# A change to a kernel

A Trainium2 kernel in raw Bass. Each change is traced through the code before it is run; then its result is given, and at the end why.

## The inputs

From the reference program:

~~~python
D_MODEL = 2048
BATCH = 1
SEQ = 256
DEPTH = 1
DEC_BATCH = 8
DEC_SEQ = 1
PAST_LEN = 2048
PAGE_SIZE = 128
POOL_WIDTH = D_MODEL // 2
POOL_WINDOWS = (2, 4, 8, 16)
N_POOL_GROUPS = len(POOL_WINDOWS)
POOL_GROUP = POOL_WIDTH // N_POOL_GROUPS
POOL_HIST = max(POOL_WINDOWS) - 1
CONV_WIDTH = D_MODEL // 2
CONV_K = 3
CONV_HIST = CONV_K - 1
D_FF = 4 * D_MODEL
IN_WIDTH = POOL_WIDTH + 3 * CONV_WIDTH + 2 * D_MODEL
N_ADA = 6
ALPHA = (2 * DEPTH) ** 0.25
BETA = (8 * DEPTH) ** -0.25
LN_EPS = 1e-5
kernel_name = "gated_pool_shortconv_deepnorm_adaln_step"
_drawn_inputs = setup_inputs
def setup_inputs(seed: int = 0) -> dict:
    key = jax.random.key(seed)
    ks = jax.random.split(key, 32)
    f32 = jnp.float32
    def nrm(k, shape, s):
        return jax.random.normal(k, shape, f32) * s
    d = {}
    d["x_prompt"] = nrm(ks[0], (BATCH, SEQ, D_MODEL), 1.0)
    d["x_sample"] = nrm(ks[1], (DEC_BATCH, DEC_SEQ, D_MODEL), 1.0)
    d["state_pool"] = nrm(ks[2], (DEPTH, DEC_BATCH, POOL_HIST, POOL_WIDTH), 1.0)
    d["state_conv"] = nrm(ks[3], (DEPTH, DEC_BATCH, CONV_HIST, CONV_WIDTH), 1.0)
    d["c_prompt"] = nrm(ks[4], (BATCH, D_MODEL), 1.0)
    d["c_sample"] = nrm(ks[5], (DEC_BATCH, D_MODEL), 1.0)
    d["w_ada"] = nrm(ks[6], (DEPTH, D_MODEL, N_ADA * D_MODEL), 0.3 * D_MODEL ** -0.5)
    d["b_ada"] = nrm(ks[7], (DEPTH, N_ADA * D_MODEL), 0.02)
    d["w_in"] = nrm(ks[8], (DEPTH, D_MODEL, IN_WIDTH), D_MODEL ** -0.5)
    d["pool_grp_w"] = nrm(ks[9], (DEPTH, N_POOL_GROUPS, POOL_GROUP, POOL_GROUP), POOL_GROUP ** -0.5)
    d["pool_scale"] = 1.0 + nrm(ks[10], (DEPTH, POOL_WIDTH), 0.1)
    d["conv_w"] = nrm(ks[11], (DEPTH, CONV_K, CONV_WIDTH), CONV_K ** -0.5)
    d["w_pool_up"] = nrm(ks[12], (DEPTH, POOL_WIDTH, D_MODEL), POOL_WIDTH ** -0.5)
    d["w_conv_up"] = nrm(ks[13], (DEPTH, CONV_WIDTH, D_MODEL), CONV_WIDTH ** -0.5)
    d["w_o"] = nrm(ks[14], (DEPTH, D_MODEL, D_MODEL), BETA * D_MODEL ** -0.5)
    d["ln1_g"] = 1.0 + nrm(ks[15], (DEPTH, D_MODEL), 0.05)
    d["ln1_b"] = nrm(ks[16], (DEPTH, D_MODEL), 0.02)
    d["w_ff1"] = nrm(ks[17], (DEPTH, D_MODEL, D_FF), D_MODEL ** -0.5)
    d["b_ff1"] = nrm(ks[18], (DEPTH, D_FF), 0.02)
    d["w_ff2"] = nrm(ks[19], (DEPTH, D_FF, D_MODEL), BETA * D_FF ** -0.5)
    d["b_ff2"] = nrm(ks[20], (DEPTH, D_MODEL), 0.02)
    d["ln2_g"] = 1.0 + nrm(ks[21], (DEPTH, D_MODEL), 0.05)
    d["ln2_b"] = nrm(ks[22], (DEPTH, D_MODEL), 0.02)
    return d
def setup_inputs(seed=0):
    import zlib
    import numpy as np
    out = dict(_drawn_inputs(seed))
    spreads = {}
    factors = {'pool_scale': 7.652, 'ln1_b': 2.88, 'b_ff1': 8.0, 'b_ff2': 8.0, 'ln2_b': 2.831}
    for name, (base, spread) in spreads.items():
        noise = np.random.default_rng([zlib.crc32(name.encode()), seed]).standard_normal(out[name].shape)
        drawn = base * np.exp(spread * noise) if base else spread * noise
        out[name] = __import__('jax').numpy.asarray(drawn.astype(out[name].dtype))
    for name, factor in factors.items():
        out[name] = (out[name] * factor).astype(out[name].dtype)
    return out
~~~

## The kernel

This version passes the check below. Parts that the changes do not touch are left out, as marked.

~~~python
from contextlib import ExitStack
import concourse.bass as bass
from concourse import mybir
F32 = mybir.dt.float32
F32R = mybir.dt.float32r
ALU = mybir.AluOpType
ACT = mybir.ActivationFunctionType
ds = bass.ds
P = 128
D = 2048
PROMPT = 256
NS = 8
TOK = PROMPT + NS
SEQS = 1 + NS
NT = D // P
PT = NT // 2
# ... lines 17 to 23 left out
KC = 4
UC = 512
MT = UC // P
US = KC * UC
# ... lines 28 to 30 left out
AR = 2
ADA_UNITS = D // P // KC
# ... lines 33 to 36 left out
U_UP = U_GRP + 4
U_WO = U_UP + 16
U_FF = U_WO + 16
# ... lines 40 to 43 left out
A_LAST = 14
A_UP = 18
A_WO = 21
GROUP = 3
G_LAST = 8
G_UP = 10
G_WO = 11
G_ALL = 12
# ... lines 52 to 54 left out
V_ALL = 272
VECTORS = ((V_BFF1, 4 * NT, "b_ff1"), (V_PSCALE, PT, "pool_scale"), (V_CONV, TAPS * PT, "conv_w"),
           (V_G1, NT, "ln1_g"), (V_B1, NT, "ln1_b"), (V_BADA, 6 * NT, "b_ada"),
# ... lines 58 to 63 stand in the diff
C_FIX = C_SEL + GROUP * SEQS
C_HIST = C_FIX + 64
C_ALL = C_HIST + 4 * NS
# ... lines 67 to 70 left out
def build_layer(nc, a, o):
    with ExitStack() as ctx:
        def sb(name, shape, dt=F32):
            return ctx.enter_context(nc.sbuf_tensor(name, shape, dt))
# ... lines 75 to 78 left out
        def sem(name):
            return ctx.enter_context(nc.semaphore(name))
# ... lines 81 to 84 left out
        ada_raw = sb("ada_raw", [P, AR, US])
        X = sb("X", [P, NT, TOK])
        at_u = here()
        Uf = sb("Uf", [P, 2 * NT, TOK])
# ... lines 89 to 93 left out
        PB = sb("PB", [P, 2 * NT, TOK])
        H = overlay("H", [P, 2 * NT, TOK], F32R, at_p)
        G = sb("G", [P, 2 * NT, TOK])
# ... lines 97 to 99 left out
        ada_row = sb("ada_row", [P, UC])
        cst = sb("cst", [P, C_ALL])
        hist_sum = sb("hist_sum", [P, PT, NS])
# ... lines 103 to 105 left out
        hist = Uf[:, 24:32, :].rearrange("p t n -> p (t n)")
        x_rows = Uf[:, 8:24, :].rearrange("p t n -> p (t n)")[:, 0:2 * D].rearrange("p (k n) -> p k n", k=2)
        x_sample = overlay("x_sample", [P, D], F32, at_w + US * 4)[0:NS, :]
        first_ada = [w[:, :, :].rearrange("p t n -> p (t n)")[:, 0:ADA_UNITS * US]
                     .rearrange("p (u c n) -> p u c n", u=ADA_UNITS, c=KC) for w in (PB, G)]
# ... lines 111 to 122 stand in the diff
        ps_ada = ctx.enter_context(nc.psum_tensor("ps_ada", [P, 512], F32))
        ps_adat = ctx.enter_context(nc.psum_tensor("ps_adat", [P, 512], F32))
        ps_a = ctx.enter_context(nc.psum_tensor("ps_a", [P, 512], F32))
        ps_b = ctx.enter_context(nc.psum_tensor("ps_b", [P, 512], F32))
# ... lines 127 to 132 stand in the diff
        unit_split = sem("unit_split")
        first_rows = sem("first_rows")
        part_done = sem("part_done")
        psum_free = sem("psum_free")
        ada_used = sem("ada_used")
        row_copied = sem("row_copied")
        adat_ready = sem("adat_ready")
        ada_ready = sem("ada_ready")
        c_t_psum, c_t_ready = sem("c_t_psum"), sem("c_t_ready")
        vec_psum, vec_ready = sem("vec_psum"), sem("vec_ready")
        hist_psum, hist_ready = sem("hist_psum"), sem("hist_ready")
        x_psum, x_ready = sem("x_psum"), sem("x_ready")
        zeroed = sem("zeroed")
        u_ready = sem("u_ready")
        z_ready, proj_ready = sem("z_ready"), sem("proj_ready")
        state_psum, state_staged = sem("state_psum"), sem("state_staged")
        gates_ready, sig_ready, x_scaled = sem("gates_ready"), sem("sig_ready"), sem("x_scaled")
        pooled_ready, yp_ready, yc_ready, mixed_ready = (
            sem("pooled_ready"), sem("yp_ready"), sem("yc_ready"), sem("mixed_ready"))
        avg_ready, ln_in, ln_mean, ln_d, ln_sq, ln_sums, ln_moment, ln_var, ln_std, ln_norm = (
            sem("avg_ready"), sem("ln_in"), sem("ln_mean"), sem("ln_d"), sem("ln_sq"), sem("ln_sums"),
            sem("ln_moment"), sem("ln_var"), sem("ln_std"), sem("ln_norm"))
        u2_coef, u2_hi_ready, u2_ready, res_ready, sum_zeroed = (
            sem("u2_coef"), sem("u2_hi_ready"), sem("u2_ready"), sem("res_ready"), sem("sum_zeroed"))
        r_ready, h_hi_ready, h_ready = sem("r_ready"), sem("h_hi_ready"), sem("h_ready")
        y_tiles, y_tail, y_psum, y_by_act, y_by_dve = (
            sem("y_tiles"), sem("y_tail"), sem("y_psum"), sem("y_by_act"), sem("y_by_dve"))
        state_out, stage_out, y_out = sem("state_out"), sem("stage_out"), sem("y_out")
        def rows(w):
            return w.rearrange("(u c p) n -> u p c n", c=KC, p=P)
        w_ada, w_in, w_pu, w_cu, w_o, w_ff1, w_ff2 = (
# ... lines 164 to 169 stand in the diff
        by_act = [(0, 2), (1, 2), (2, 1), (2, 2), (3, 1), (3, 2)]
        def wait_y_copied(eng, c, t):
            if (c, t) in by_dve:
# ... lines 173 to 179 left out
        def split_slot_free(n):
            return (n + 1) * MT
        def done(n, m=MT - 1):
# ... lines 183 to 188 stand in the diff
        @block.sync
        def _(sp):
            def load_main(s, n, src, size=US):
                sp.wait_ge(unit_split, slot_free(n))
                chunks = size // src.shape[-1]
                dst = raw[:, s, 0:size].rearrange("p (c n) -> p c n", c=chunks)
                sp.dma_start(dst, src).then_inc(raw_landed[s], 16)
            def load_ada(b, u, col):
# ... lines 197 to 202 stand in the diff
                src = (src.rearrange("k (r n) -> (k r) n", n=P) if len(src.shape) == 2
                       else src.rearrange("(r n) -> r n", n=P))
                sp.dma_start(ada_row[r:r + rows_, c * P:(c + 1) * P], src).then_inc(vec_landed, 16)
            sp.dma_start(raw[0:SEQS - NS, 3, :], a["c_prompt"]).then_inc(c_landed, 16)
            sp.dma_start(raw[SEQS - NS:SEQS, 3, :], a["c_sample"]).then_inc(c_landed, 16)
            sp.dma_start(cst[:, :], a["cst"]).then_inc(c_landed, 16)
            for u in range(ADA_UNITS):
                sp.dma_start(first_ada[0][:, u], w_ada[u][:, :, SH1 * P:SH1 * P + UC]).then_inc(first_landed[u], 16)
                for at, n, name in VECTORS[3 * u:3 * u + 3]:
                    load_rows(at, n, name)
            xp = a["x_prompt"][0].rearrange("(t p) n -> t p n", p=P)
            for t in range(2):
                sp.dma_start(x_rows[:, t, 0:UC], xp[t][:, 0:UC]).then_inc(x_landed, 16)
            sp.dma_start(x_sample, a["x_sample"][:, 0, :]).then_inc(x_landed, 16)
            for u in range(ADA_UNITS):
                sp.dma_start(first_ada[1][:, u], w_ada[u][:, :, SC1 * P:SC1 * P + UC]).then_inc(
                    first_landed[ADA_UNITS + u], 16)
            for t in range(2):
                sp.dma_start(x_rows[:, t, UC:D], xp[t][:, UC:D]).then_inc(rest_landed, 16)
            sp.wait_ge(c_t_psum, 1)
            with sp.Fori(0, 3) as q:
                with sp.Fori(0, 4) as i:
# ... lines 225 to 261 stand in the diff
                wait_y_copied(sp, c, t)
                if t < 2:
                    sp.dma_start(yp[t][:, cols], raw[:, t, cols]).then_inc(y_out, 16)
                else:
                    sp.dma_start(o["y_sample"][:, 0, cols], raw[0:NS, t, cols]).then_inc(y_out, 16)
            sp.wait_ge(y_out, 12 * 16)
        @block.gpsimd
        def _(pool):
# ... lines 270 to 316 left out
            pool.wait_ge(part_done, done(U_WO - 1))
            nc.gpsimd.memset(sum_x, 0.0).then_inc(sum_zeroed, 1)
# ... lines 319 to 337 stand in the diff
            xs = X[:, :, PROMPT:TOK]
            g_tt(xs, G[:, 0:NT, PROMPT:TOK], res_scale.unsqueeze(2).to_broadcast([P, NT, NS]), ALU.mult)
            pool.drain()
            g_tt(xs, xs, res_bias[:, :, 1:SEQS], ALU.add)
            pool.drain().then_inc(res_ready, 1)
            pool.wait_ge(part_done, done(U_FF + 3 * 32 + 15))
            nc.gpsimd.memset(sum_x, 0.0).then_inc(sum_zeroed, 1)
            pool.wait_ge(ln_norm, U2_ALL + 4)
            for t in range(12, 16):
                last = g_ts(X[:, t, :], G[:, t, :], vec[:, V_G2 + t:V_G2 + t + 1], vec[:, V_B2 + t:V_B2 + t + 1],
                            ALU.mult, ALU.add)
            last.then_inc(y_tail, 1)
        @block.scalar
        def _(act):
            def hi_part(s, nth, n, size=US):
                act.wait_ge(raw_landed[s], landed(nth))
                act.wait_ge(part_done, split_slot_free(n))
                nc.scalar.activation(w_hi[:, s % HL, 0:size], raw[:, s, 0:size], ACT.Copy).then_inc(hi_ready, 1)
            def copy_row(g, b):
                if isinstance(b, int) and b < 2:
                    act.wait_ge(first_rows, b + 1)
                else:
                    act.wait_ge(ada_used, (b - 1) * ADA_UNITS + AR)
                if isinstance(b, int) and b == 0:
                    act.wait_ge(vec_psum, 1)
                else:
                    act.wait_ge(adat_ready, g)
                nc.scalar.copy(ada_row[:, :], ps_ada[:, :]).then_inc(row_copied, 1)
# ... lines 366 to 390 left out
            def sigmoid(t, n, count):
                act.wait_ge(gates_ready, count)
# ... lines 393 to 398 left out
            hi_part(1, 16, U_GRP + 1, GW)
            sigmoid(28, 4, 5).then_inc(sig_ready, 1)
            for j in range(1, 4):
                hi_part((j + 1) % RAW, 16 + (j + 1) // 4, U_GRP + j + 1, GW if j < 3 else US)
# ... lines 403 to 406 left out
            def hi_up(n, turn=False):
                for j in range(4):
# ... lines 409 to 432 stand in the diff
            def squares_at(l, j):
                if j == 1:
# ... lines 435 to 438 left out
            def std(l):
                act.drain()
                act.wait_ge(ln_var, l + 1)
                nc.scalar.activation(rstd, var, ACT.Sqrt).then_inc(ln_std, 1)
            for j in range(4):
                hi_part((j + 1) % RAW, 24 + (j + 1) // 4, 12 + U_WO + j + 1)
# ... lines 445 to 447 left out
            hi_part(1, 25, U_FF + 1)
            def scale_u2(t):
                nc.scalar.activation(Uf[:, t + t // 4 * 4 + 4, 0:PROMPT], G[:, t, 0:PROMPT], ACT.Identity,
                                     bias=ada[:, SH2 + t, 0:1], scale=ada[:, SC2 + t, 0:1])
            for t in range(KC):
                act.wait_ge(ln_norm, t + 1)
                scale_u2(t)
# ... lines 455 to 462 stand in the diff
                act.drain()
                nc.scalar.copy(U[:, 8 * c:8 * c + 4, :], Uf[:, 8 * c + 4:8 * c + 8, :]).then_inc(u2_hi_ready, 1)
            def square(b, i):
                act.wait_ge(r_ready, b)
                r = PB[:, H_LO + 4 * i:H_LO + 4 * i + 4, :]
# ... lines 468 to 478 stand in the diff
                        if not last or i < 3 or j == 0:
                            hi_part((j + 3) % RAW, q * 8 + 29 + i + (j + 3) // 4, q * 32 + U_FF + 19 + 4 * i + j)
                        if last and i == 2 and j == 3:
# ... lines 482 to 488 stand in the diff
            std(1)
            for c in range(3):
                act.wait_ge(ln_norm, U2_ALL + c + 1)
                for t in range(4 * c, 4 * c + 4):
                    last = nc.scalar.activation(X[:, t, :], G[:, t, :], ACT.Identity,
                                                bias=vec[:, V_B2 + t:V_B2 + t + 1], scale=vec[:, V_G2 + t:V_G2 + t + 1])
                last.then_inc(y_tiles, 1)
            for c, t in by_act:
# ... lines 497 to 499 left out
                nc.scalar.copy(raw[0:n, t, c * UC:(c + 1) * UC], y_bank[k % len(y_bank)][0:n, :]).then_inc(y_by_act, 1)
        @block.vector
        def _(dve):
            tt, ts, stt, cp = (nc.vector.tensor_tensor, nc.vector.tensor_scalar,
                               nc.vector.scalar_tensor_tensor, nc.vector.tensor_copy)
            def lo_part(s, n, size=US):
                dve.wait_ge(hi_ready, n + 1)
                tt(w_lo[:, s % HL, 0:size], raw[:, s, 0:size], w_hi[:, s % HL, 0:size].bitcast(F32),
                   ALU.subtract).then_inc(unit_split, 1)
            def take_ada(g, *tiles):
                dve.wait_ge(adat_ready, g + 1)
                w = len(tiles) * SEQS
                src = ps_adat[:, 0:MT * w].rearrange("p (t s) -> p t s", t=MT)
                for k, tile in enumerate(tiles):
                    at = w - SEQS * (k + 1)
                    bias = vec[:, ds(tile + V_BADA, MT)].unsqueeze(2).to_broadcast([P, MT, SEQS])
                    r = tt(ada[:, ds(tile, MT), :], src[:, :, at:at + SEQS], bias, ALU.add)
                r.then_inc(ada_ready, 1)
# ... lines 518 to 535 left out
            def split_u(q):
                hi4, lo4 = ds(q * 8, KC), ds(q * 8 + KC, KC)
                split(U[:, hi4, :], U[:, lo4, :], Uf[:, lo4, :]).then_inc(u_ready, 1)
# ... lines 539 to 542 left out
            cp(c_t[:, :, C_AT:C_AT + SEQS], ps_adat[:, 0:NT * SEQS].rearrange("p (t s) -> p t s", t=NT)).then_inc(c_t_ready, 1)
            dve.wait_ge(vec_psum, 1)
            cp(vec[:, :], ps_a[:, 0:V_ALL]).then_inc(vec_ready, 1)
# ... lines 546 to 602 left out
            def in_block(q, i, steady=True, first=False):
                for j in range(4):
                    last = not steady and i == 3 and j == 3
                    lo_part((j + 1) % RAW, q * 16 + 4 * i + j + 1, GW if last else US)
                    for m in range(MT):
                        t = 16 * i + 4 * j + m
                        dst = PB[:, t, :] if t < 32 else G[:, t - 32, :]
                        dve.wait_ge(part_done, done(q * 16 + 4 * i + j, m))
                        if first:
                            cp(dst, bank[m][:, 0:TOK]).then_inc(psum_free, 1)
# ... lines 613 to 637 left out
            for g in range(4):
                dve.wait_ge(part_done, done(U_GRP + g))
# ... lines 640 to 645 left out
                if g % 2:
                    hi4 = slice(POOL_HI + 2 * g - 2, POOL_HI + 2 * g + 2)
                    lo4 = slice(POOL_LO + 2 * g - 2, POOL_LO + 2 * g + 2)
                    split(U[:, hi4, :], U[:, lo4, :], Uf[:, lo4, :]).then_inc(yp_ready, 1)
            nc.vector.memset(ones, 1.0 / D).then_inc(avg_ready, 1)
            dve.wait_ge(sig_ready, 1)
            def up_block(n):
                for j in range(4):
# ... lines 654 to 656 left out
                    for m in range(MT):
                        dve.wait_ge(part_done, done(n * 4 + U_UP + j, m))
# ... lines 659 to 663 left out
                split(H[:, ds(n * 4 + MIX_HI, MT), :], M[:, ds(n * 4, MT), :], lo).then_inc(mixed_ready, 1)
# ... lines 665 to 669 left out
            def add_gated(n, x0, gate):
                dve.drain()
                for m in range(MT):
                    dve.wait_ge(part_done, done(n, m))
# ... lines 674 to 676 left out
                    tt(small[:, m, :], bank[m][:, PROMPT:TOK], gt[:, 1:SEQS], ALU.mult).then_inc(psum_free, 1)
# ... lines 678 to 695 left out
            def early_norm(l, j):
                if j == 0:
                    dve.wait_ge(ln_mean, 2 * l + 1)
# ... lines 699 to 707 left out
                if j == 2:
# ... lines 709 to 714 left out
                    tt(G[:, NT, :], G[:, NT, :], G[:, NT + 1, :], ALU.add).then_inc(ln_sums, 1)
            def last_gated(n, gate):
                dve.drain()
                for m in range(MT):
                    t = NT - MT + m
                    gt = ada[:, gate + t, :]
                    dve.wait_ge(part_done, done(n, m))
                    tt(small[:, m, :], bank[m][:, PROMPT:TOK], gt[:, 1:SEQS], ALU.mult)
                    stt(G[:, t, 0:PROMPT], bank[m][:, 0:PROMPT], gt[:, 0:1], G[:, t, 0:PROMPT],
                        ALU.mult, ALU.add).then_inc(psum_free, 1)
                    dve.drain()
                    tt(G[:, t, PROMPT:TOK], G[:, t, PROMPT:TOK], small[:, m, :], ALU.add).then_inc(ln_d, 1)
                    if m in (1, 2):
                        dve.drain()
                        r = tt(last_sum, last_sum if m == 2 else G[:, t - 1, :], G[:, t, :], ALU.add)
                r.then_inc(ln_in, 1)
            def norm(l):
                sq = G[:, 2 * NT - MT:2 * NT, :]
                for k in (0, 2):
# ... lines 734 to 740 stand in the diff
                dve.wait_ge(ln_moment, l + 1)
                stt(var, ps_b[:, 0:TOK], EPS, off_sq, ALU.add, ALU.subtract).then_inc(ln_var, 1)
            def finish_rstd(l):
                dve.wait_ge(ln_std, l + 1)
                nc.vector.reciprocal(rstd, rstd)
                dve.drain()
            def less_off(t, n, cols):
                w = cols.stop - cols.start
                tt(G[:, t:t + n, cols], G[:, t:t + n, cols], off[:, cols].unsqueeze(1).to_broadcast([P, n, w]),
                   ALU.subtract)
            def normalise(t, n, cols):
                w = cols.stop - cols.start
                dve.drain()
                return tt(G[:, t:t + n, cols], G[:, t:t + n, cols],
                          rstd[:, cols].unsqueeze(1).to_broadcast([P, n, w]), ALU.mult)
            with dve.Fori(0, 3) as n:
                for j in range(4):
# ... lines 758 to 764 stand in the diff
                early_norm(0, j)
            last_gated(15 + U_WO, GA1)
            prompt, sample, every = slice(0, PROMPT), slice(PROMPT, TOK), slice(0, TOK)
            def sample_u2():
                normalise(0, NT, sample)
                dve.drain()
                s = Uf[:, :, :].rearrange("p (c e) n -> p c e n", e=2 * KC)[:, :, KC:2 * KC, PROMPT:TOK]
                g = G[:, 0:NT, PROMPT:TOK].rearrange("p (c e) n -> p c e n", e=KC)
                sc, sh = (ada[:, v:v + NT, 1:SEQS].rearrange("p (c e) n -> p c e n", e=KC) for v in (SC2, SH2))
# ... lines 774 to 776 left out
            def lo_u2(c, t, n):
                dve.wait_ge(u2_hi_ready, c)
                hi = t + t // KC * KC
                tt(U[:, hi + KC:hi + KC + n, :], Uf[:, hi + KC:hi + KC + n, :], U[:, hi:hi + n, :].bitcast(F32),
                   ALU.subtract).then_inc(u2_ready, 1)
            norm(0)
            less_off(0, 1, prompt)
# ... lines 784 to 789 stand in the diff
                    less_off(t, 1, prompt)
                normalise(t, 1, prompt).then_inc(ln_norm, 1)
                if t:
                    lo_u2(t, t - 1, 1)
# ... lines 794 to 810 stand in the diff
                            for m in range(MT):
                                t = 4 * i + m
                                dve.wait_ge(part_done, done(q * 32 + U_FF + 4 * i + 3, m))
                                bias = vec[:, ds(q * 16 + V_BFF1 + t, 1)]
                                r = ts(PB[:, H_LO + t, :], bank[m][:, 0:TOK], bias, 0.0, ALU.add, ALU.max)
                                r.then_inc(psum_free, 1)
# ... lines 817 to 823 stand in the diff
                        if j == 2:
                            if last and i == 3:
                                last_gated(q * 32 + U_FF + 31, GA2)
                            else:
                                add_gated(q * 32 + U_FF + 19 + 4 * i, 4 * i, GA2)
                            if last and i < 3:
                                sum_in(1, 4 * i)
                            if last and i == 2:
                                early_total()
                        if not last or i < 3 or j == 0:
                            lo_part((j + 3) % RAW, q * 32 + U_FF + 19 + 4 * i + j)
                        if last:
                            if i == 2 and j >= 2:
# ... lines 837 to 843 stand in the diff
            less_off(0, 4, every)
            finish_rstd(1)
            for c in range(4):
                if c:
                    less_off(4 * c, 4, every)
                normalise(4 * c, 4, every).then_inc(ln_norm, 1)
            for c, t in by_dve:
                k = 3 * c + t
                dve.wait_ge(y_psum, k + 1)
                cp(raw[:, t, c * UC:(c + 1) * UC], y_bank[k % len(y_bank)][:, :]).then_inc(y_by_dve, 1)
        @block.tensor
        def _(pe):
            mm = nc.tensor.matmul
# ... lines 857 to 866 left out
            def unit(j, n, t0, hi, lo, first=True, last=True, early=None):
                pe.wait_ge(unit_split, split_done(n))
                for m in range(MT):
# ... lines 870 to 876 left out
                    r.then_inc(part_done, 1)
            def four_chunks(u, w, at=C_AT, first=True, last=True):
                for j in range(KC):
                    r = mm(ps_ada[32 * j:32 * j + 32, :], c_t[:, KC * u + j, ds(at, 32)], w[:, j, :],
                           start=first and u == 0, stop=last and u == ADA_UNITS - 1)
                return r
# ... lines 883 to 894 left out
            def first_block(b, between={}):
                if b:
                    pe.wait_ge(row_copied, b)
                for u in range(ADA_UNITS):
                    pe.wait_ge(first_landed[ADA_UNITS * b + u], 16)
                    r = four_chunks(u, first_ada[b][:, u])
                    if u == ADA_UNITS - 1:
# ... lines 902 to 904 left out
            def ada_unit(b, u, g, at, first, last):
                pe.wait_ge(ada_landed[u % AR], ((b - 2) * 2 + u // AR + 1) * 16)
# ... lines 907 to 912 stand in the diff
                    pe.wait_ge(ada_ready, g)
                w = blocks * SEQS
                for m in range(MT):
                    r = mm(ps_adat[:, w * m:w * (m + 1)], ada_row[:, m * P:(m + 1) * P],
                           cst[:, C_SEL:C_SEL + w], start=True, stop=True)
                r.then_inc(adat_ready, 1)
            pe.sem_inc(part_done, HL * MT)
            pe.sem_inc(ada_used, AR)
            pe.wait_ge(c_landed, 3 * 16)
            for t in range(NT):
                r = nc.tensor.transpose(ps_adat[:, SEQS * t:SEQS * (t + 1)], raw[0:SEQS, 3, t * P:(t + 1) * P],
# ... lines 924 to 943 left out
            ada_turn(0)
            first_block(1)
            ada_turn(1)
# ... lines 947 to 951 left out
                unit(j, q * 16 + i * 4 + j, q * 64 + i * 16 + 4 * j, (U, q * 8), (U, q * 8 + KC))
            with pe.Fori(0, 3) as q:
# ... lines 954 to 960 stand in the diff
            pe.wait_ge(u_ready, 4)
# ... lines 962 to 968 stand in the diff
            for g in range(4):
                pe.wait_ge(unit_split, split_done(U_GRP + g))
                for m in range(2):
# ... lines 972 to 977 left out
                    r.then_inc(part_done, MT // 2)
            pe.wait_ge(proj_ready, 1)
            for t in range(PT):
                b, cols = (ps_a, ps_b)[t // 4], slice(t % 4 * P, t % 4 * P + P)
                nc.tensor.transpose(b[0:HIST + NS, cols], PB[:, Z + t, PROMPT - HIST:TOK], ident)
                r = mm(b[V_AT:V_AT + CH + NS, cols], PB[:, CC + t, PROMPT - CH:TOK], ident, start=True, stop=True)
            r.then_inc(state_psum, 1)
# ... lines 985 to 991 stand in the diff
                        pe.wait_ge(yp_ready, j + 1)
                    else:
# ... lines 994 to 997 left out
            ada_turn(G_UP, 3)
            up_block(3, with_ada=False)
            def pe_early_mean(l):
                pe.wait_ge(ln_in, 2 * l + 1)
                mm(ps_a[:, 0:TOK], ones, early_sum, start=True, stop=True).then_inc(ln_mean, 1)
# ... lines 1003 to 1029 stand in the diff
                for c in range(KC):
                    pe.wait_ge(u2_ready, c + 1)
                    for m in range(MT):
                        if c == 0:
                            pe.wait_ge(psum_free, bank_free(t0 + m))
# ... lines 1035 to 1043 stand in the diff
                for j in range(4):
# ... lines 1045 to 1051 stand in the diff
                    ff2_block(q, i)
            with pe.Fori(0, 4) as i:
                ff1_block(3, i)
            with pe.Fori(0, 3) as i:
                ff2_block(3, i)
            ff2_block(3, 3, early={0: lambda: pe_early_mean(1), 3: lambda: pe_early_moment(1)})
            norm(1)
            for c in range(4):
# ... lines 1060 to 1063 left out
                for t in range(3):
                    k = 3 * c + t
                    if k >= len(y_bank):
                        wait_y_copied(pe, *divmod(k - len(y_bank), 3))
                    n, at = (P, t * P) if t < 2 else (NS, PROMPT)
# ... lines 1069 to 1102 left out
~~~

## The check

Each version is built for the chip and then run in the instruction-level simulator with its race detector on. The run must end, and the outputs must be finite and agree with the reference within bounds. A version can fail by a data race, a semaphore race, a deadlock, NaN or inf, wrong values, a read of memory that it has not written, or a refusal by the build. The simulator fills memory that was never written with NaN and refuses most reads of bytes that still belong to an earlier tile.

## Change 1, to the kernel above

~~~diff
--- before.py
+++ after.py
@@ -58,6 +58,9 @@
            (V_BFF2, NT, "b_ff2"), (V_G2, NT, "ln2_g"), (V_B2, NT, "ln2_b"))
 SH1, SC1, GA1, SH2, SC2, GA2 = (NT * i for i in range(6))
 C_AT = (GROUP - 1) * SEQS
+GAP_ADA = 12
+GAP_HELD = 4
+GAP_FIRST, GAP_NEXT = 2, (4, 3, 3)
 U2_ALL = KC + 3
 LN_D = 3 + MT
 C_ID, C_SEL = 0, 128
@@ -111,12 +114,11 @@
         zs = PB[:, 28:32, :].rearrange("p t n -> p (t n)")
         vs = PB[:, 4:8, :].rearrange("p t n -> p (t n)")
         ones = hist_conv[:, :, :].rearrange("p t s -> p (t s)")
-        rstd = ada_raw[:, 0, 0:TOK]
-        off = ada_raw[:, 1, 0:TOK]
-        seq_tmp = ada_raw[:, 1, 528:528 + NT * SEQS].rearrange("p (t s) -> p t s", t=NT)
-        res_bias = ada_raw[:, 1, 672:672 + NT * SEQS].rearrange("p (t s) -> p t s", t=NT)
-        res_scale = ada_raw[:, 1, 816:816 + NT]
-        alpha_b = ada_raw[:, 1, 832:832 + NT]
+        rstd, off = G[:, NT + 8, :], G[:, NT + 9, :]
+        seq_tmp = G[:, 2 * NT - 1, 0:NT * SEQS].rearrange("p (t s) -> p t s", t=NT)
+        res_bias = G[:, NT + 10, 0:NT * SEQS].rearrange("p (t s) -> p t s", t=NT)
+        res_scale = G[:, NT + 10, NT * SEQS:NT * SEQS + NT]
+        alpha_b = G[:, NT + 10, NT * (SEQS + 1):NT * (SEQS + 1) + NT]
         pair, sum_x = Uf[:, 8:10, :], Uf[:, 10:12, :]
         early_sum, last_sum, off_sq, guess, var = (Uf[:, 16 + i, :] for i in range(5))
         bank = [ctx.enter_context(nc.psum_tensor(f"main{i}", [P, 512], F32)) for i in range(BANKS)]
@@ -127,6 +129,7 @@
         raw_landed = [sem(f"raw_landed{i}") for i in range(RAW)]
         ada_landed = [sem(f"ada_landed{i}") for i in range(AR)]
         first_landed = [sem(f"first_landed{i}") for i in range(2 * ADA_UNITS)]
+        gap_landed = [sem(f"gap_landed{i}") for i in range(GAP_ADA)]
         c_landed, x_landed, rest_landed, vec_landed, hist_landed = (
             sem("c_landed"), sem("x_landed"), sem("rest_landed"), sem("vec_landed"), sem("hist_landed"))
         hi_ready = sem("hi_ready")
@@ -164,6 +167,12 @@
             rows(a[n][0]) for n in ("w_ada", "w_in", "w_pool_up", "w_conv_up", "w_o", "w_ff1", "w_ff2"))
         w_grp = a["pool_grp_w"][0].rearrange("g (c p) n -> g p c n", p=P)
         ada_u = ada_raw[:, :, :].rearrange("p s (c n) -> p s c n", c=KC)
+        def eight_tiles(w, t):
+            return w[:, t:t + 8, :].rearrange("p t n -> p (t n)")[:, 0:US].rearrange("p (c n) -> p c n", c=KC)
+        gap_slot = [ada_u[:, 0], ada_u[:, 1], eight_tiles(Uf, 0), eight_tiles(PB, 8),
+                    eight_tiles(PB, 16), eight_tiles(PB, 24), eight_tiles(PB, 0)]
+        gap_slot += [gap_slot[k] for k in (0, 1, 3, 4, 5)]
+        gap_after = {7: 0, 8: 1, 9: 3, 10: 4, 11: 5}
         x_bank = bank + [ps_a, ps_b]
         y_bank = bank + [ps_ada, ps_adat, ps_a, ps_b]
         by_dve = [(0, 0), (0, 1), (1, 0), (1, 1), (2, 0), (3, 0)]
@@ -183,6 +192,8 @@
             return (n + HL) * MT + m + 1
         def split_done(n):
             return RAW + n + 1
+        def gap_used(k):
+            return AR + (A_WO - 2) * ADA_UNITS + k + 1
         def bank_free(t):
             return t + 1
         block = ctx.enter_context(nc.Block())
@@ -197,6 +208,9 @@
                 s = u % AR
                 sp.wait_ge(ada_used, slot_free(ADA_UNITS * (b - 2) + u))
                 sp.dma_start(ada_u[:, s], w_ada[u][:, :, ds(col, UC)]).then_inc(ada_landed[s], 16)
+            def load_pair(b, j, col):
+                for u in range(j + 1 - AR, j + 1):
+                    load_ada(b, u, col)
             def load_rows(at, rows_, name):
                 c, r = divmod(at, P)
                 src = a[name][0]
@@ -225,37 +239,68 @@
                     n0 = sp.snap(q * 16 + i * 4)
                     for j in range(4):
                         load_main(j, n0 + j, w_in[ds(q, 1)][0][:, :, ds((i * 4 + j) * UC, UC)])
-                        load_ada(q * 4 + i + 2, j, (i * 16 + q * 4 + 4) * P)
+                        if j % AR:
+                            load_pair(q * 4 + i + 2, j, (i * 16 + q * 4 + 4) * P)
             with sp.Fori(0, 4) as i:
                 for j in range(4):
                     load_main(j, i * 4 + 48 + j, w_in[3][:, :, ds((i * 4 + j) * UC, UC)])
-                    load_ada(i + A_LAST, j, (i * 4 + SC2 + 4) * P)
+                    if j % AR:
+                        load_pair(i + A_LAST, j, (i * 4 + SC2 + 4) * P)
             for g in range(4):
                 load_main(g, U_GRP + g, w_grp[g], GW)
             def load_up(n, with_ada):
                 for j in range(4):
                     load_main(j, n * 4 + U_UP + j, (w_pu if j < 2 else w_cu)[j % 2][:, :, ds(n * UC, UC)])
-                    if with_ada:
-                        load_ada(n + A_UP, j, (n * NT + GA1) * P)
-            def load_wo(n, with_ada):
+                    if with_ada and j % AR:
+                        load_pair(n + A_UP, j, (n * NT + GA1) * P)
+            def load_wo(n):
                 for j in range(4):
                     load_main(j, n * 4 + U_WO + j, w_o[j][:, :, ds(n * UC, UC)])
-                    if with_ada:
-                        load_ada(n + A_WO, j, (n * 4 + GA2 + 4) * P)
-            with sp.Fori(0, 3) as n:
-                load_up(n, True)
-            load_up(3, False)
-            with sp.Fori(0, 3) as n:
-                load_wo(n, True)
-            load_wo(3, False)
-            with sp.Fori(0, 4) as q:
-                with sp.Fori(0, 4) as i:
-                    for j in range(4):
-                        load_main(j, q * 32 + i * 4 + U_FF + j, w_ff1[j][:, :, ds((q * 4 + i) * UC, UC)])
+            def load_gap(k):
+                if k in gap_after:
+                    sp.wait_ge(ada_used, gap_used(gap_after[k]))
+                elif k < 2:
+                    sp.wait_ge(ada_used, gap_used(-1))
+                elif k < GAP_HELD:
+                    sp.wait_ge(part_done, done(U_WO - 1))
+                else:
+                    sp.wait_ge(part_done, done(U_FF - 1))
+                col = (GA2 + 4 + k // ADA_UNITS * 4) * P
+                sp.dma_start(gap_slot[k], w_ada[k % ADA_UNITS][:, :, col:col + UC]).then_inc(gap_landed[k], 16)
+            def load_ff1(q, i, j):
+                load_main(j, q * 32 + i * 4 + U_FF + j, w_ff1[j][:, :, ds((q * 4 + i) * UC, UC)])
+            def load_ff2(q):
                 with sp.Fori(0, 4) as i:
                     for j in range(4):
                         load_main(j, q * 32 + i * 4 + U_FF + 16 + j,
                                   w_ff2[ds(q * 4 + j, 1)][0][:, :, ds(i * UC, UC)])
+            with sp.Fori(0, 3) as n:
+                load_up(n, True)
+            load_up(3, False)
+            load_wo(0)
+            load_wo(1)
+            for k in range(GAP_HELD):
+                load_gap(k)
+            load_wo(2)
+            load_wo(3)
+            for j in range(4):
+                load_ff1(0, 0, j)
+            for k in range(GAP_HELD, GAP_ADA - 2):
+                load_gap(k)
+            load_ff1(0, 1, 0)
+            for k in range(GAP_ADA - 2, GAP_ADA):
+                load_gap(k)
+            for j in range(1, 4):
+                load_ff1(0, 1, j)
+            with sp.Fori(2, 4) as i:
+                for j in range(4):
+                    load_ff1(0, i, j)
+            load_ff2(0)
+            with sp.Fori(1, 4) as q:
+                with sp.Fori(0, 4) as i:
+                    for j in range(4):
+                        load_ff1(q, i, j)
+                load_ff2(q)
             yp = o["y_prompt"][0].rearrange("(t p) n -> t p n", p=P)
             for c, t in ((0, 0), (0, 1), (1, 0), (1, 1), (0, 2), (1, 2), (2, 0), (2, 1), (2, 2), (3, 0), (3, 1), (3, 2)):
                 cols = slice(c * UC, (c + 1) * UC)
@@ -319,19 +364,19 @@
             def per_seq(col):
                 return vec[:, col:col + NT].unsqueeze(2).to_broadcast([P, NT, SEQS])
             sc2, sh2, ga2 = ada[:, SC2:SC2 + NT, :], ada[:, SH2:SH2 + NT, :], ada[:, GA2:GA2 + NT, :]
-            pool.wait_ge(ada_ready, G_ALL)
+            pool.wait_ge(ada_ready, G_UP + 1)
             g_tt(seq_tmp, sc2, per_seq(V_B1), ALU.mult)
             pool.drain()
             g_tt(sh2, sh2, seq_tmp, ALU.add)
             g_tt(sc2, sc2, per_seq(V_G1), ALU.mult)
             pool.drain().then_inc(u2_coef, 1)
+            pool.wait_ge(ada_ready, G_ALL)
             g_ts(res_scale, vec[:, V_G1:V_G1 + NT], ALPHA, None, ALU.mult)
             g_ts(alpha_b, vec[:, V_B1:V_B1 + NT], ALPHA, None, ALU.mult)
             g_tt(res_bias, ga2, per_seq(V_BFF2), ALU.mult)
             pool.drain()
             g_tt(res_bias, res_bias, alpha_b.unsqueeze(2).to_broadcast([P, NT, SEQS]), ALU.add)
             pool.drain()
-            pool.wait_ge(u2_ready, U2_ALL)
             for t in range(NT):
                 g_ts(X[:, t, 0:PROMPT], G[:, t, 0:PROMPT], res_scale[:, t:t + 1], res_bias[:, t, 0:1],
                      ALU.mult, ALU.add)
@@ -409,24 +454,22 @@
                     if j == 3 and turn:
                         copy_row(G_UP, A_UP + 2)
                     hi_part((j + 1) % RAW, n + 17 + (j + 1) // 4, n * 4 + U_UP + j + 1)
-            def hi_wo(n, turn=False):
-                for j in range(4):
-                    if j == 3 and turn:
-                        copy_row(G_WO, A_WO + 2)
+            def hi_wo(n):
+                for j in range(4):
                     hi_part((j + 1) % RAW, n + 21 + (j + 1) // 4, n * 4 + U_WO + j + 1)
             with act.Fori(0, 2) as n:
                 hi_up(n)
             hi_up(2, turn=True)
             hi_up(3)
-            with act.Fori(0, 2) as n:
+            with act.Fori(0, 3) as n:
                 hi_wo(n)
-            hi_wo(2, turn=True)
             def squares(l, c):
                 act.wait_ge(ln_d, LN_D * l + c + 1)
                 nc.scalar.activation(G[:, NT + 4 * c:NT + 4 * c + 4, :], G[:, 4 * c:4 * c + 4, :],
                                      ACT.Square).then_inc(ln_sq, 1)
             def last_squares(l):
-                nc.scalar.activation(rstd[:, 0:1], ones[:, 0:1], ACT.Sqrt)
+                act.wait_ge(u2_coef, 1)
+                nc.scalar.activation(G[:, 2 * NT - 1, 0:1], ones[:, 0:1], ACT.Sqrt)
                 for t in range(NT - MT, NT):
                     act.wait_ge(ln_d, LN_D * l + 3 + t - (NT - MT) + 1)
                     nc.scalar.activation(G[:, NT + t, :], G[:, t, :], ACT.Square).then_inc(ln_sq, 1)
@@ -455,8 +498,8 @@
                 act.drain()
                 nc.scalar.copy(U[:, t, :], Uf[:, KC + t, :]).then_inc(u2_hi_ready, 1)
             for c in range(1, 4):
-                if c == 3:
-                    hi_part(2, 25, U_FF + 2)
+                if c > 1:
+                    hi_part(c, 25, U_FF + c)
                 act.wait_ge(ln_norm, KC + c)
                 for t in range(4 * c, 4 * c + 4):
                     scale_u2(t)
@@ -468,11 +511,15 @@
                 nc.scalar.activation(r, r, ACT.Square)
                 act.drain()
                 nc.scalar.copy(H[:, 4 * i:4 * i + 4, :], r).then_inc(h_hi_ready, 1)
-            def ff_quarter(q, last=False):
+            def ff_quarter(q, first=False, last=False):
                 for i in range(4):
                     for j in range(4):
                         if j == 3:
                             square(q * 4 + i + 1, i)
+                        if first and i == 0 and j == 0:
+                            continue
+                        if first and i == 0 and j == 1:
+                            copy_row(G_WO, A_WO + 2)
                         hi_part((j + 3) % RAW, q * 8 + 25 + i + (j + 3) // 4, q * 32 + U_FF + 4 * i + j + 3)
                 for i in range(4):
                     for j in range(4):
@@ -482,7 +529,8 @@
                             squares_at(1, 1)
                         if last and i == 3 and j == 0:
                             squares_at(1, 2)
-            with act.Fori(0, 3) as q:
+            ff_quarter(0, first=True)
+            with act.Fori(1, 3) as q:
                 ff_quarter(q)
             ff_quarter(3, last=True)
             last_squares(1)
@@ -734,7 +782,7 @@
                     dve.wait_ge(ln_sq, LN_D * l + 3 + k + 2)
                     tt(sq[:, k, :], sq[:, k, :], sq[:, k + 1, :], ALU.add).then_inc(ln_sums, 1)
                 dve.wait_ge(ln_mean, 2 * l + 2)
-                cp(off, ps_ada[:, 0:TOK])
+                cp(off, ps_adat[:, 0:TOK])
                 dve.drain()
                 tt(off_sq, off, off, ALU.mult)
                 dve.drain()
@@ -758,7 +806,6 @@
                     lo_part((j + 1) % RAW, n * 4 + U_WO + j + 1)
                 add_gated(n * 4 + U_WO + 3, n * 4, GA1)
                 sum_in(0, n * 4)
-            take_ada(G_WO, GA2 + 4, GA2 + 8, GA2 + 12)
             early_total()
             for j in range(4):
                 lo_part((j + 1) % RAW, 12 + U_WO + j + 1)
@@ -784,6 +831,7 @@
             less_off(0, NT, sample)
             finish_rstd(0)
             dve.wait_ge(u2_coef, 1)
+            dve.wait_ge(ada_used, gap_used(2))
             sample_u2()
             for t in range(KC):
                 if t:
@@ -794,17 +842,17 @@
             lo_u2(KC, KC - 1, 1)
             for c in range(1, 4):
                 less_off(4 * c, 4, prompt)
-                normalise(4 * c, 4, prompt).then_inc(ln_norm, 1)
                 if c > 1:
                     lo_u2(KC + c - 1, 4 * c - 4, 4)
-                if c < 3:
-                    lo_part(c, U_FF + c)
+                normalise(4 * c, 4, prompt).then_inc(ln_norm, 1)
+                lo_part(c, U_FF + c)
             lo_u2(KC + 3, 12, 4)
+            dve.wait_ge(ada_used, gap_used(GAP_ADA - 1))
             def lo_h(b, i):
                 dve.wait_ge(h_hi_ready, b)
                 tt(H[:, H_LO + 4 * i:H_LO + 4 * i + 4, :], PB[:, H_LO + 4 * i:H_LO + 4 * i + 4, :],
                    H[:, 4 * i:4 * i + 4, :].bitcast(F32), ALU.subtract).then_inc(h_ready, 1)
-            def ff_quarter(q, last=False):
+            def ff_quarter(q, first=False, last=False):
                 for i in range(4):
                     for j in range(4):
                         if j == 2:
@@ -817,7 +865,11 @@
                             dve.drain().then_inc(r_ready, 1)
                         if j == 3:
                             lo_h(q * 4 + i + 1, i)
+                        if first and i == 0 and j == 0:
+                            continue
                         lo_part((j + 3) % RAW, q * 32 + U_FF + 4 * i + j + 3)
+                        if first and i == 0 and j == 3:
+                            take_ada(G_WO, GA2 + 4, GA2 + 8, GA2 + 12)
                 dve.wait_ge(res_ready, 1)
                 for i in range(4):
                     for j in range(4):
@@ -837,7 +889,8 @@
                                 early_norm(1, j - 2)
                             if i == 3 and j == 0:
                                 early_norm(1, 2)
-            with dve.Fori(0, 3) as q:
+            ff_quarter(0, first=True)
+            with dve.Fori(1, 3) as q:
                 ff_quarter(q)
             ff_quarter(3, last=True)
             norm(1)
@@ -907,6 +960,10 @@
                 if u == 0 and first:
                     pe.wait_ge(row_copied, g)
                 four_chunks(u, ada_u[:, u % AR], at, first, last).then_inc(ada_used, 1)
+            def ada_pair(b, j, g, at, first, last):
+                if j % AR == 0:
+                    for u in range(j, j + AR):
+                        ada_unit(b, u, g, at, first, last)
             def ada_turn(g, blocks=1):
                 pe.wait_ge(row_copied, g + 1)
                 if not (isinstance(g, int) and g == 0):
@@ -954,7 +1011,7 @@
                 with pe.Fori(0, 2) as h:
                     for e in range(2):
                         for j in range(4):
-                            ada_unit(q * 4 + h * 2 + e + 2, j, q * 2 + h + 2, SEQS * (e + 1), e == 0, e == 1)
+                            ada_pair(q * 4 + h * 2 + e + 2, j, q * 2 + h + 2, SEQS * (e + 1), e == 0, e == 1)
                             pe.wait_ge(u_ready, q + 1)
                             in_unit(q, h * 2 + e, j)
                     ada_turn(q * 2 + h + 2, 2)
@@ -962,7 +1019,7 @@
             with pe.Fori(0, 2) as h:
                 for e in range(2):
                     for j in range(4):
-                        ada_unit(h * 2 + e + A_LAST, j, h + G_LAST, SEQS * (e + 1), e == 0, e == 1)
+                        ada_pair(h * 2 + e + A_LAST, j, h + G_LAST, SEQS * (e + 1), e == 0, e == 1)
                         in_unit(3, h * 2 + e, j)
                 ada_turn(h + G_LAST, 2)
             pe.wait_ge(pooled_ready, 1)
@@ -985,7 +1042,7 @@
             def up_block(n, with_ada=True):
                 for j in range(4):
                     if with_ada:
-                        ada_unit(n + A_UP, j, G_UP, n * SEQS, n == 0, n == 2)
+                        ada_pair(n + A_UP, j, G_UP, n * SEQS, n == 0, n == 2)
                     k = KC * (j % 2)
                     hi, lo = (((U, POOL_HI + k), (U, POOL_LO + k)), ((U, CONV_HI + k), (H, XC + k)))[j // 2]
                     if j < 2:
@@ -1003,27 +1060,33 @@
             def pe_early_moment(l):
                 pe.wait_ge(ln_sums, 3 * l + 1)
                 mm(ps_b[:, 0:TOK], ones, G[:, NT, :], start=True, stop=False)
-            def wo_block(n, with_ada=True, early={}):
-                for j in range(4):
-                    if with_ada:
-                        ada_unit(n + A_WO, j, G_WO, n * SEQS, n == 0, n == 2)
+            def wo_block(n, early={}):
+                for j in range(4):
                     pe.wait_ge(mixed_ready, j + 1)
                     unit(j, n * 4 + U_WO + j, n * 4 + T_WO, (H, MIX_HI + KC * j), (M, KC * j),
                          j == 0, j == 3, early.get(j))
             pe.wait_ge(avg_ready, 1)
             for n in range(3):
                 wo_block(n)
-            ada_turn(G_WO, 3)
-            wo_block(3, with_ada=False, early={0: lambda: pe_early_mean(0), 3: lambda: pe_early_moment(0)})
+            wo_block(3, early={0: lambda: pe_early_mean(0), 3: lambda: pe_early_moment(0)})
             def norm(l):
                 pe.wait_ge(ln_in, 2 * l + 2)
-                mm(ps_ada[:, 0:TOK], ones, last_sum, start=True, stop=False)
+                mm(ps_adat[:, 0:TOK], ones, last_sum, start=True, stop=False)
                 pe.wait_ge(ln_d, LN_D * (l + 1))
-                mm(ps_ada[:, 0:TOK], ones, G[:, NT - 1, :], start=False, stop=True).then_inc(ln_mean, 1)
+                mm(ps_adat[:, 0:TOK], ones, G[:, NT - 1, :], start=False, stop=True).then_inc(ln_mean, 1)
                 pe.wait_ge(ln_sums, 3 * l + 2)
                 mm(ps_b[:, 0:TOK], ones, G[:, 2 * NT - 4, :], start=False, stop=False)
                 pe.wait_ge(ln_sums, 3 * l + 3)
                 mm(ps_b[:, 0:TOK], ones, G[:, 2 * NT - 2, :], start=False, stop=True).then_inc(ln_moment, 1)
+            def gap_ada(first, count):
+                for k in range(first, first + count):
+                    pe.wait_ge(gap_landed[k], 16)
+                    if k == 0:
+                        pe.wait_ge(row_copied, G_WO)
+                    b, u = divmod(k, ADA_UNITS)
+                    four_chunks(u, gap_slot[k], b * SEQS, b == 0, b == 2).then_inc(ada_used, 1)
+                return first + count
+            at = gap_ada(0, GAP_FIRST)
             norm(0)
             def first_chunks(n, t0):
                 pe.wait_ge(unit_split, split_done(n))
@@ -1035,9 +1098,11 @@
                         r = three(bank[m][:, 0:TOK], w_of(0, c, m), U[:, c, :], U[:, KC + c, :], c == 0, False)
                         if c == KC - 1:
                             r.then_inc(part_done, 1)
-            def ff1_block(q, i):
+            def ff1_block(q, i, gap={}):
                 first_chunks(q * 32 + i * 4 + U_FF, q * 32 + i * 4 + T_FF)
                 for j in range(1, 4):
+                    if j in gap:
+                        gap_ada(*gap[j])
                     pe.wait_ge(u2_ready, KC + j)
                     unit(j, q * 32 + i * 4 + U_FF + j, q * 32 + i * 4 + T_FF, (U, 8 * j), (U, 8 * j + KC), False, j == 3)
             def ff2_block(q, i, early={}):
@@ -1045,7 +1110,14 @@
                     pe.wait_ge(h_ready, q * 4 + j + 1)
                     unit(j, q * 32 + i * 4 + U_FF + 16 + j, q * 32 + i * 4 + T_FF + 16, (H, KC * j), (H, H_LO + KC * j),
                          j == 0, j == 3, early.get(j))
-            with pe.Fori(0, 3) as q:
+            at = gap_ada(at, GAP_NEXT[0])
+            ff1_block(0, 0, gap={1: (at, GAP_NEXT[1]), 2: (at + GAP_NEXT[1], GAP_NEXT[2])})
+            ada_turn(G_WO, 3)
+            with pe.Fori(1, 4) as i:
+                ff1_block(0, i)
+            with pe.Fori(0, 4) as i:
+                ff2_block(0, i)
+            with pe.Fori(1, 3) as q:
                 with pe.Fori(0, 4) as i:
                     ff1_block(q, i)
                 with pe.Fori(0, 4) as i:
~~~

### Trace

1. Hunks in order.
- Constants `GAP_ADA`, `GAP_HELD`, `GAP_FIRST`, `GAP_NEXT` are added.
- `rstd`, `off`, `seq_tmp`, `res_bias`, `res_scale`, `alpha_b` move from `ada_raw` to G tiles 24, 25, 31, 26.
- Twelve `gap_landed` semaphores, `gap_slot`, `gap_after` and `gap_used` are added.
- sync: ada loads go in pairs, and the GA2 blocks become gap loads, four between the w_o loads and the rest around FF1.
- gpsimd: `u2_coef` is computed at `ada_ready >= 11`, and the wait on `u2_ready` is dropped.
- scalar: `copy_row(G_WO, ...)` moves into the first FF quarter, `hi_part(3)` comes earlier, and the dummy Sqrt writes G tile 31.
- vector: `off` is read from `ps_adat`, there are two waits on `ada_used`, `take_ada(G_WO)` moves, and `normalise` and `lo_u2` swap.
- tensor: `ada_pair`, `gap_ada`, norm in `ps_adat`, first FF quarter peeled.

2. Shapes. Eight tiles hold 8*264 = 2112 values, and `[0:US]` takes 2048 as 4 x 512. `res_bias` has 144 values, `res_scale` is 144..159 and `alpha_b` 160..175, inside 264. `seq_tmp` needs 144. All operands are fp32 in SBUF, legal for GpSimd, which touches no PSUM here.

3. Do the paired loads starve? sync issues main 0, main 1, ada 0, ada 1, main 2, main 3, ada 2, ada 3. PE at j=0 needs ada 0 and 1, which sit behind main 1; that load needs the split of the unit three before, which PE has passed. At j=2 it needs ada 2 and 3, behind main 3, whose raw slot held the unit before j=0, also split. Slots 0 and 1 are freed at PE j=0. No cycle.

4. Count `ada_used`. It starts at AR = 2. Blocks 2..20 are 19*4 = 76 units, giving 78. `gap_used(k)` = 2+76+k+1: k=-1 gives 78, k=2 gives 81, k=11 gives 90. `copy_row(G_WO, 23)` waits for 22*4+2 = 90. PE runs 2+4+3+3 = 12 gap units, k = 0..11. All agree.

5. Slot reuse. k=7,8,9,10,11 reuse the slots of 0,1,3,4,5 and wait for exactly `gap_used` of those. Each load has its own semaphore, so no two DMAs in flight share a count, the hazard the Trainium skill's DMA page describes.

6. First contents of the new slots. Slot 2 is Uf 0..7, slot 3 is PB 8..15, both after `done(U_WO - 1)`, when the up matmuls have finished. The printed sums use Uf 8..11 and 16..20, disjoint from slot 2. Do w_o matmuls still read PB 8..15 through H or M? The values of MIX_HI and XC and M's overlay are left out, so this is not settled. PB 16..31 and 0..7 are filled after `done(U_FF - 1)`, when every w_o matmul is complete.

7. Later writers of those slots. `sample_u2` writes Uf 4..7 among others, behind `ada_used >= 81`, so slot 2 has been read; `ln_norm` follows, which holds ACT's writes to U and Uf. FF writes PB only after `ada_used >= 90` on vector, and ACT's H writes wait for `r_ready`, which comes after it.

8. Deadlock around FF1 block 0? ACT at c=2 does `hi_part(2)`, needing unit U_FF complete. PE needs gaps 2..5 and `u2_ready` 4. Gaps 4 and 5 follow main loads 0..3, which need splits up to U_FF-1, done in the last w_o block. Vector gives 3 in the loop and the fourth from `lo_u2(KC, ...)`. ACT at c=3 needs U_FF+1 complete: PE needs gaps 6..8, `u2_ready` 5 and the split of U_FF+1. Vector gives the fifth at c=2 once ACT has finished c=1, and split U_FF+1 at c=1.

9. Continue to j=2: gaps 9..11 need main load (0,1,0), whose raw slot was split at U_FF, and gaps 3, 4, 5 used. `u2_ready` 6 comes at c=3 after ACT's c=2; 7 comes last. ACT's `copy_row` then sees 90, and PE's `ada_turn` sees `row_copied` 12. Vector does `lo_part` U_FF+4, evacuates block 0, does `lo_part` U_FF+5 and U_FF+6, then `take_ada`. Unit U_FF+4 must complete for `hi_part` U_FF+6; PE reaches it after `ada_turn`, needing nothing from `take_ada`. Closed.

10. Skipped trips: with `first`, i=0, j=0 both engines skip unit U_FF+3, which each handled at c=3. `raw_landed` count 25 for slot 3 equals the old formula q*8+25+0+(0+3)//4 = 25. The order of `hi_ready` stays 1, 2, 3.

11. PSUM. Norm 0 writes `ps_adat` while the gap group stays open in `ps_ada`: different banks, so no `first_mm` clears the other's bits. Vector copies `off` before `u2_ready` advances, so `ada_turn` cannot overwrite it. `at` = b*9 with start only at k=0 and stop at b=2 matches the old block order; u==0 in `four_chunks` is the only start per quadrant.

12. G tiles 24..26. ACT's squares for c=2 fill 24..27. Are they consumed before `off` and `rstd` are written? `early_norm` folds them before `ln_sums`, on vector ahead of `cp(off, ...)`; ACT writes `rstd` after `ln_var`. `res_*` waits for `ada_ready` 12, given after the fold. At l=1 the squares come in quarter 3, after `res_ready`.

13. Dropped `u2_ready` wait: `ada_ready` 12 is incremented by vector after `lo_u2(KC + 3, ...)`, hence after every normalise. gpsimd then reads finished G, and `res_ready` still gates FF2.

14. G tile 31. gpsimd writes `seq_tmp` after `done(U_WO - 1)` and `ada_ready >= 11`. Tile 31 held a gate (`sigmoid(28, 4, 5)`). Could vector's `up_block(3)` still read it? If `take_ada(G_UP, ...)` stands before `up_block(3)`, the part_done wait covers PE but not vector's multiply. That line and the gate reads are left out (665 to 669 and 659 to 663), so the order is neither shown nor refuted. Afterwards ACT's Sqrt and squares wait for `u2_coef`, after the last read of `seq_tmp`.

15. Weighing. Every printed count agrees and no cycle appears. The riskiest new access is `seq_tmp` in G tile 31, which rests on `pool.wait_ge(ada_ready, G_UP + 1)` with an unseen position of the matching increment; if that position is early, the failure would be a data race. Second is PB 8..15 during w_o. No printed line establishes a fault, so the forecast is a pass with considerable doubt.

Verdict before the run: it passes the check (chance of passing: 60 in 100).

### Result

The version failed with a data race.

~~~text
RaceCondition: Single-core race (core 0)
WRITE(G) without proper synchronization with prior op WRITE(G) which is DVE instruction #491, but this WRITE is only synchronized with DVE instructions through #486.
Prior Instruction I-2964 : DVE TensorTensor wait:S[part_done]>=344 out=[dt.float32@G_set+8184:[[8448, 128], [1, 264]]] in=[dt.float32@main3_set:[[512, 128], [1, 264]], dt.float32@G_set+8184:[[8448, 128], [1, 264]]] op=AluOpType.mult  update:S[psum_free]++1
Current Instruction I-725 :  PL TensorTensor wait:S[ada_ready]>=11 out=[dt.float32@G_set+8184:[[8448, 128], [1, 144]]] in=[dt.float32@ada_set+576:[[864, 128], [1, 144]], dt.float32@vec_set+112:[[272, 128], [1, 16], [0, 9]]] op=AluOpType.mult 
~~~

## Trying a fix

Step 14: gpsimd I-725 writes `seq_tmp` at `ada_ready` 11, while DVE #491, `up_block(3)`'s product at `part_done` 344, writes the same tile. The fourth `mixed_ready` ends that block. The dummy Sqrt, also moved into tile 31, gets a drain before the squares overwrite it.

~~~diff
--- before.py
+++ after.py
@@ -366,4 +366,5 @@
             sc2, sh2, ga2 = ada[:, SC2:SC2 + NT, :], ada[:, SH2:SH2 + NT, :], ada[:, GA2:GA2 + NT, :]
             pool.wait_ge(ada_ready, G_UP + 1)
+            pool.wait_ge(mixed_ready, 4)
             g_tt(seq_tmp, sc2, per_seq(V_B1), ALU.mult)
             pool.drain()
@@ -471,4 +472,5 @@
                 act.wait_ge(u2_coef, 1)
                 nc.scalar.activation(G[:, 2 * NT - 1, 0:1], ones[:, 0:1], ACT.Sqrt)
+                act.drain()
                 for t in range(NT - MT, NT):
                     act.wait_ge(ln_d, LN_D * l + 3 + t - (NT - MT) + 1)
~~~

The split that raises `mixed_ready` to 4 follows DVE #491 in program order, so GpSimd starts after it. Vector reaches that split without any later GpSimd work, and no count changes; the drain waits only for scalar work already issued. The remaining doubt is a second race hidden by the first, above all the gap load into PB 8 to 15 or another access in a left-out line. Chance of passing: 77 in 100.

The patched version passed the check.

The run confirms that the message's race is gone and that no further one shows; the patched version was not run on a chip. `mixed_ready` cures the fault: the `seq_tmp` product, which `done(U_WO - 1)` already held until the last up matmul, now also waits until Vector has used that block. The added `act.drain()` was not tested alone, so neither its need nor a fault there is proven. The forecast's "without any later GpSimd work" rests partly on left-out lines, and so does its naming of #491, since the line of the gate product is left out.

## Why change 1 failed

The rule comes from the message and the code: a wait on the producer of a value does not order its consumer. A `part_done` count shows that a matmul has finished, not that Vector has used its result, and an `ada_ready` increment made earlier in Vector's stream says nothing of the products after it. Before the change, `seq_tmp` lay in slot 1 of `ada_raw`, a buffer of the ada loads and not a gate tile, and stood behind a later wait, `G_ALL`.

A chip would be exposed too: the Trainium skill's architecture page calls unsynchronised concurrent access to the same memory a real hazard, and the gated data or `seq_tmp` could be corrupted. On a chip.

The trace in hindsight. Step 14 reached the place: "the part_done wait covers PE but not vector's multiply". It then left the order open, and step 15 turned that into a pass. Printed code leaned the other way. PE runs `ada_turn(G_UP, 3)` before `up_block(3, with_ada=False)`, so block G_UP is available to Vector before the last up block. The base vector code likewise had `take_ada(G_WO, ...)` before its last w_o block. No printed wait ahead of the `seq_tmp` product named a Vector increment made after the last gate product.

The second suspicion, PB 8..15 during w_o, is not a fault that the simulator finds: the patched version keeps those gap loads. The counts of step 4, 78, 81 and 90, hold. Step 9 is wrong on one load, without effect on the result: `load_gap(9)` is issued before `load_ff1(0, 1, 0)`, so only gaps 10 and 11 stand behind that main load.

To carry over. When scratch moves into a tile that another engine still reads or writes, require a wait that is ordered, directly or through other engines, after that engine's last access. A count showing only that the matmul feeding that access is complete does not give this order.
